# A change to a kernel

A Trainium2 kernel in raw Bass. Each change is traced through the code before it is run; then its result is given, and at the end why.

## The inputs

From the reference program:

~~~python
D_MODEL = 1024
BATCH = 1
SEQ = 2048
DEPTH = 1
GRID_W = 64
CTX_LEN = 256
MLA_HEADS = 8
MLA_Q_RANK = 256
MLA_KV_RANK = 128
MLA_NOPE = 64
MLA_ROPE = 32
MLA_V = 64
RET_HEADS = 8
RET_DK = 64
RET_DV = 64
RET_CHUNK = 128
N_EXPERTS = 16
EC_CAPACITY = 2
D_EXPERT = 768
Q_BLOCK = 128
ROPE_BASE = 10000.0
EPS = 1e-6
MIX_WIDTH = MLA_HEADS * MLA_V + RET_HEADS * RET_DV
IN_SIZES = (MLA_Q_RANK, MLA_KV_RANK, MLA_ROPE, RET_HEADS * RET_DK, RET_HEADS * RET_DK, RET_HEADS * RET_DV, RET_HEADS * RET_DV)
IN_SPLITS = tuple(int(s) for s in np.cumsum(IN_SIZES)[:-1])
D_IN = int(sum(IN_SIZES))
kernel_name = 'hybrid_mla_retention_ec_dit'
_drawn_inputs = setup_inputs
def setup_inputs(seed: int = 0) -> dict:
    key = jax.random.key(seed)
    ks = jax.random.split(key, 24)
    f32 = jnp.float32
    def nrm(k, shape, scale):
        return jax.random.normal(k, shape, f32) * scale
    def gain(k, shape):
        return 1.0 + 0.05 * jax.random.normal(k, shape, f32)
    L = DEPTH
    head_exp = 5.0 + jnp.arange(RET_HEADS, dtype=f32)
    return {
        'x': nrm(ks[0], (BATCH, SEQ, D_MODEL), 1.0),
        'c': nrm(ks[1], (BATCH, D_MODEL), 1.0),
        'ctx': nrm(ks[2], (BATCH, CTX_LEN, D_MODEL), 1.0),
        'c_ctx': nrm(ks[3], (D_MODEL,), 1.0),
        'w_ada': nrm(ks[4], (L, D_MODEL, 6 * D_MODEL), 0.5 * D_MODEL ** -0.5),
        'b_ada': nrm(ks[5], (L, 6 * D_MODEL), 0.02),
        'g_norm_mix': gain(ks[6], (L, D_MODEL)),
        'g_norm_ffn': gain(ks[7], (L, D_MODEL)),
        'w_in': nrm(ks[8], (L, D_MODEL, D_IN), D_MODEL ** -0.5),
        'g_q_lora': gain(ks[9], (L, MLA_Q_RANK)),
        'g_kv_lora': gain(ks[10], (L, MLA_KV_RANK)),
        'w_uq': nrm(ks[11], (L, MLA_Q_RANK, MLA_HEADS * (MLA_NOPE + MLA_ROPE)), MLA_Q_RANK ** -0.5),
        'w_ukv': nrm(ks[12], (L, MLA_KV_RANK, MLA_HEADS * (MLA_NOPE + MLA_V)), MLA_KV_RANK ** -0.5),
        'ret_exp_fwd': head_exp + 0.1 * jax.random.normal(ks[13], (L, RET_HEADS), f32),
        'ret_exp_bwd': head_exp + 0.1 * jax.random.normal(ks[14], (L, RET_HEADS), f32),
        'g_ret': gain(ks[15], (L, RET_HEADS * RET_DV)),
        'w_o': nrm(ks[16], (L, MIX_WIDTH, D_MODEL), MIX_WIDTH ** -0.5),
        'w_router': nrm(ks[17], (L, D_MODEL, N_EXPERTS), D_MODEL ** -0.5),
        'w_exp_gate': nrm(ks[18], (L, N_EXPERTS, D_MODEL, D_EXPERT), D_MODEL ** -0.5),
        'w_exp_up': nrm(ks[19], (L, N_EXPERTS, D_MODEL, D_EXPERT), D_MODEL ** -0.5),
        'w_exp_down': nrm(ks[20], (L, N_EXPERTS, D_EXPERT, D_MODEL), D_EXPERT ** -0.5),
        'g_final': gain(ks[21], (D_MODEL,)),
    }
def setup_inputs(seed=0):
    import zlib
    import numpy as np
    out = dict(_drawn_inputs(seed))
    spreads = {}
    factors = {'b_ada': 2.959,
     'g_norm_mix': 3.78,
     'g_norm_ffn': 4.962,
     'g_q_lora': 8.0,
     'g_kv_lora': 8.0,
     'w_uq': 3.123,
     'g_ret': 7.226}
    for name, (base, spread) in spreads.items():
        noise = np.random.default_rng([zlib.crc32(name.encode()), seed]).standard_normal(out[name].shape)
        drawn = base * np.exp(spread * noise) if base else spread * noise
        out[name] = __import__('jax').numpy.asarray(drawn.astype(out[name].dtype))
    for name, factor in factors.items():
        out[name] = (out[name] * factor).astype(out[name].dtype)
    return out
~~~

## The kernel

This version passes the check below. Parts that the changes do not touch are left out, as marked.

~~~python
import concourse.bass as bass
from concourse import mybir
from contextlib import ExitStack, contextmanager
F32 = mybir.dt.float32
U32 = mybir.dt.uint32
ALU = mybir.AluOpType
ACT = mybir.ActivationFunctionType
AX = mybir.AxisListType
P = 128
D = 1024
KD = D // P
SEQ, CTX = 2048, 256
TC, TM = CTX // P, SEQ // P
T = TC + TM
TOK = T * P
H = 8
NOPE, ROPE, DV = 64, 32, 64
DQ = NOPE + ROPE
QR, KVR = 256, 128
LAT = QR + KVR + ROPE
RW = 512
IN_PARTS = (slice(0, LAT), slice(LAT, LAT + RW), slice(LAT + RW, LAT + 2 * RW))
GRID_W = 64
ROPE_BASE = 10000.0
EPS = 1e-6
E, CAP, FE = 16, 2 * SEQ // 16, 768
# ... lines 27 to 31 left out
class Signal:
    def __init__(self, sem, per=1, lead=2, unit=1, start=None):
        self.sem, self.per, self.lead, self.unit = sem, per, lead, unit
        self.start = lead * per * unit if start is None else start
    def again(self, turns, per, unit=1):
        return Signal(self.sem, per, lead=0, unit=unit, start=self.value(turns - 1))
# ... lines 38 to 40 left out
    def wait(self, eng, turn, k=None):
        eng.wait_ge(self.sem, self.value(turn, k))
# ... lines 43 to 45 left out
class ParitySignal:
    def __init__(self, nc, ctx, name, n=1):
        self.n = n
        self.sems = [ctx.enter_context(nc.semaphore(f"{name}_{x}")) for x in ("even", "odd")]
    def wait(self, eng, turn, u):
        eng.wait_ge(self.sems[u], turn * (16 * self.n) + (2 - u) * 16 * self.n)
def signals(nc, ctx, stage, steps, dma=(), unprimed=()):
# ... lines 53 to 72 left out
class Settled:
    def __init__(self, nc, ctx):
        self.sem = ctx.enter_context(nc.semaphore("waits_settled"))
    def __call__(self, eng):
        eng.sem_inc(self.sem, 1)
def split_tensor(nc, ctx, name, shape):
    F32R = mybir.dt.float32r
    parts = ctx.enter_context(nc.sbuf_tensor(name, shape, F32R))
    size = 4
    for n in shape[1:]:
        size *= n
    whole = nc.alloc_sbuf_tensor_at(f"{name}_whole", shape, F32, offset=nc.sbuf_base - size)
    return parts, whole
# ... lines 86 to 101 left out
def load_project_weights(sp, ins, w, part, loaded):
    if part < 3:
        c = IN_PARTS[part]
        at = 0 if part == 0 else RW
        dst, src = w["in_whole"][:, 1, :, c], ins["w_in"][0].rearrange("(k p) n -> p k n", p=P)[:, :, c.start + at:c.stop + at]
    elif part == 3:
        dst, src = w["uq"][:, :, :], ins["w_uq"][0].rearrange("(k p) n -> p k n", p=P)
    else:
        ukv = ins["w_ukv"][0].rearrange("p (h c d) -> p h c d", h=H, c=2)
        dst, src = (w["k"], w["v"])[part - 4][:, :, :], ukv[:, :, part - 4, :]
    sp.dma_start(dst, src).then_inc(loaded[part + 1 if part < 3 else 0], 16)
def project(nc, ins, perm, scratch, weights, w_loaded, xt, rope, x_loaded, tables, sg, settled):
    with stage_semaphores(nc) as sem, ExitStack() as ctx:
        def sb(name, shape, dt=F32):
            return ctx.enter_context(nc.sbuf_tensor(name, shape, dt))
        w_in, w_uq, w_k, w_v = (weights[n] for n in ("in", "uq", "k", "v"))
# ... lines 118 to 125 left out
        krT = sb("kr_T", [ROPE, P])
        rterm = sb("ret_terms", [P, 2, RW])
        MW = 256
        MODS = 4 * D // MW
        mod_acc = sb("mod_sums", [P, MW])
# ... lines 131 to 134 left out
        w_qg = perm["w_qg"] = nc.alloc_sbuf_tensor_at("w_query_gate_whole", [P, 2, KD, RW], F32, offset=perm["w_qg_at"])
        mod_w = nc.alloc_sbuf_tensor_at("ada_rest", [P, 2, KD, MW], F32, offset=perm["w_qg_at"] + KD * RW * 4)
        hT, hT_whole = zip(*[split_tensor(nc, ctx, f"h_T{u}", [P, 2, KD, P]) for u in range(2)])
# ... lines 138 to 143 left out
        cos_m, sin_m = rope[:, :, 128:128 + ROPE], rope[:, :, 128 + ROPE:]
        rk, rv = (sb(f"ret_{n}_rows", [P, RW]) for n in "kv")
        kz = sb("k_zeta", [P, H, 2, 64])
        st = [sb(f"chunk_state{u}", [P, RW]) for u in range(2)]
        banks = [ctx.enter_context(nc.psum_tensor(f"bank{b}", [P, 512], F32)) for b in range(8)]
# ... lines 149 to 154 stand in the diff
        NCH = 4
        CW = 2 * D // NCH
        temps = [perm["w_qg_at"]]
# ... lines 158 to 174 left out
        acc = temp("decay_series", [P, 2 * H])
# ... lines 176 to 213 left out
        def _(sp):
            def load_x(row, u):
                sp.dma_start(xt[u][:, :], ins["x_all"][bass.ds(row, P), :]).then_inc(x_loaded.sems[u], 32)
            def load_tables(row, u):
                sp.dma_start(rope[:, u, :], ins["rope_tables"][bass.ds(row, P), :]).then_inc(tables.sems[u], 32)
            def store(t, ready, src, dst, stored):
# ... lines 220 to 228 stand in the diff
                sp.dma_start(mod_bias[0:1, u, :], ins["b_ada"][0:1, c]).then_inc(mod_loaded.sems[u], 32)
            def start_loads():
# ... lines 231 to 238 left out
                for r0, k, src in ((ROW_BADA, 48, ins["b_ada"]), (ROW_GMIX, 8, ins["g_norm_mix"]),
                                   (ROW_GFFN, 8, ins["g_norm_ffn"]), (ROW_GQ, 2, ins["g_q_lora"]),
                                   (ROW_GKV, 1, ins["g_kv_lora"])):
                    sp.dma_start(rows[r0:r0 + k, :], src.rearrange("o (j p) -> (o j) p", p=P)).then_inc(s_rows, 16)
# ... lines 243 to 253 left out
                for part in range(2, 6):
                    load_project_weights(sp, ins, weights, part, w_loaded)
            start_loads()
            sp.wait_ge(h_kept, 2)
            sp.dma_start(scratch["h"][0:P], kept).then_inc(sg["h_stored"].sem, 16)
            def turn(t, u, ahead, queries):
# ... lines 260 to 265 stand in the diff
                    load_x(row + 2 * P, u)
                if ahead:
# ... lines 268 to 270 left out
                    if queries:
                        sg["q_roped"].wait(sp, t - TC - 1)
                        settled(sp)
                    load_tables(row + P, 1 - u)
                if t0 == 1:
# ... lines 276 to 287 stand in the diff
                    sp.sem_inc(h_kept, 1)
                if ahead:
                    store(t + 1, "hT", hT_whole[1 - u][:, 1, :, :], scratch["h"][bass.ds(row + P, P)], "h_stored")
                store(t, "latT", krT[:, :], scratch["kT"][4, 0:ROPE, at], "kr_stored")
# ... lines 292 to 299 stand in the diff
                    sp.wait_ge(zero_state, 1)
                sg["state"].wait(sp, t - 1)
                settled(sp)
                store(t, "u_back", st[u][:, :], scratch["state"][at, :], "state_stored")
# ... lines 304 to 306 left out
            for n in ("kr_stored", "k_stored", "v_stored", "rk_stored", "rv_stored", "h_stored", "state_stored"):
                sg[n].wait(sp, T - 1)
            sg["q_stored"].wait(sp, TM - 1)
            sg["mod_stored"].wait(sp, MODS - 1)
        def xT(pe, t, u):
            sg["x_normed"].wait(pe, t)
            if not (isinstance(t, int) and t < TC + 2):
                sg["qT_rows"].wait(pe, t - TC - 2, 1)
# ... lines 315 to 423 left out
        def _(act):
# ... lines 425 to 449 left out
            def round_h(t, u):
                sg["z_psum"].wait(act, t - 2)
                for g in range(2):
                    k = slice(4 * g, 4 * g + 4)
                    sg["hT"].wait(act, t, 2 * g + 2)
                    act.activation(hT[u][:, 0, k, :], hT_whole[u][:, 1, k, :], ACT.Copy).then_inc(sg["h_rounded"].sem, 1)
# ... lines 456 to 537 left out
        def _(dve):
# ... lines 539 to 549 left out
                    dve.tensor_tensor(o, banks[5 + g][:, :].rearrange("p (k n) -> p k n", k=4), last(sc, P), ALU.mult).then_inc(sg["hT"].sem, 1)
                    sg["hT"].wait(dve, t, 2 * g + 1)
                    dve.tensor_tensor(o, o, last(sh, P), ALU.add).then_inc(sg["hT"].sem, 1)
            def rest(t, u):
# ... lines 554 to 560 left out
                    dve.tensor_tensor(hT[u][:, 1, k, :], hT_whole[u][:, 1, k, :], hT[u][:, 0, k, :].bitcast(F32), ALU.subtract).then_inc(sg["h_rest"].sem, 1)
            def rope_ret(t, u, bank, dst, scale, sig, stored):
                src = halves(banks[bank][:, :])
# ... lines 564 to 579 left out
                                             ALU.mult, ALU.add).then_inc(sg["mod_sums"].sem, 1)
# ... lines 581 to 677 left out
            def fold_modulation():
# ... lines 679 to 684 left out
                for w, t0, t1 in ((1, 0, TC), (0, TC, T)):
                    dve.tensor_copy(perm["tile_scale"][:, t0:t1, :], mid(perm["modcols"][:, w, 8:16], t1 - t0)).then_inc(s_fold, 1)
                    dve.tensor_copy(perm["tile_shift"][:, t0:t1, :], mid(perm["modcols"][:, w, 0:8], t1 - t0)).then_inc(s_fold, 1)
# ... lines 688 to 703 left out
            rest(0, 0)
            dve.wait_ge(s_dec_a, 14)
            dve.memset(st[0][0:64, :], 0.0).then_inc(zero_state, 1)
            dve.memset(mod_bias[:, :, :], 0.0).then_inc(zero_state, 1)
            dve.wait_ge(zero_state, 2)
# ... lines 709 to 715 stand in the diff
        F32R = mybir.dt.float32r
        w_hi = sb("w_query_gate_hi", [P, 2, KD, RW], F32R)
# ... lines 718 to 723 stand in the diff
        rk = [sb(f"chunk_k{u}", [P, RW]) for u in range(2)]
        rv = [sb(f"chunk_v{u}", [P, RW]) for u in range(2)]
        back = [sb(f"chunk_back{u}", [P, RW]) for u in range(2)]
        rq = sb("chunk_q", [P, RW])
        gate = sb("chunk_gate", [P, RW])
# ... lines 729 to 742 left out
        gret = sb("g_ret_rows", [P, RW])
        banks = [ctx.enter_context(nc.psum_tensor(f"rbank{b}", [P, 512], F32)) for b in range(8)]
# ... lines 745 to 751 stand in the diff
        b = slice(64, P)
        def heads(ap):
# ... lines 754 to 760 left out
        def _(sp):
            def load_h(row, u):
                sp.dma_start(hT_whole[u][:, 1, :, :], scratch["h"][bass.ds(row, P)]).then_inc(h_loaded.sems[u], 32)
                sp.dma_start(rope[:, u, :], ins["rope_tables"][bass.ds(row, P), :]).then_inc(h_loaded.sems[u], 32)
            def load_k(row, u):
                sp.dma_start(rk[u][:, :], scratch["rk"][bass.ds(row, P), :]).then_inc(kb_loaded.sems[u], 32)
            def load_back(row, u):
                sp.dma_start(back[u][b, :], scratch["state"][bass.ds(row + 64, 64), :]).then_inc(kb_loaded.sems[u], 32)
# ... lines 769 to 781 stand in the diff
            first_carry.wait(sp, 0, 2)
            load_back(top, 1)
            def turn(r, u, first, ahead):
                row = (T - 3) * P - r * P
                if ahead == 2:
# ... lines 787 to 794 left out
                    load_k(row, u)
                    load_back(row + P, u)
# ... lines 797 to 802 stand in the diff
            pool.memset(power[:, :], -0.5).then_inc(power_set.sem, 1)
            power_set.wait(pool, 0)
# ... lines 805 to 826 left out
            power_of(TM - 1)
        @block.tensor
        def _(pe):
            def z(r, u, bank, part, first):
                for k in range(KD):
# ... lines 832 to 842 stand in the diff
                sg["gate"].wait(pe, r - 1)
                z(r, u, 1, 1, first)
# ... lines 845 to 899 left out
        def _(act):
            def evacuate_kq(r):
                sg["s_psum"].wait(act, r - 1)
                for bank, dst in ((0, kTs), (1, qTs)):
                    sg["chunk_T"].wait(act, r, bank + 1)
                    act.activation(dst[:, :, :].rearrange("p a n -> p (a n)"), banks[2 + bank][:, :], ACT.Copy).then_inc(sg["chunk_kqT"].sem, 1)
# ... lines 906 to 914 left out
            def store(r):
                sg["y_T"].wait(act, r)
                act.activation(mixT[:, :, bass.ds((TM - 1) * P - r * P, P)], banks[7][:, :].rearrange("p (a n) -> p a n", a=4), ACT.Copy).then_inc(sg["mix_stored"].sem, 1)
            def round_h(r, u):
                h_loaded.wait(act, r, u)
                sg["z_psum"].wait(act, r - 2)
                act.activation(hT[u][:, 0, :, :], hT_whole[u][:, 1, :, :], ACT.Copy).then_inc(sg["h_rounded"].sem, 1)
# ... lines 922 to 925 left out
            def turn(r, u, first, ahead):
# ... lines 927 to 931 left out
                    store(r - 1)
                if ahead == 2:
# ... lines 934 to 945 stand in the diff
            store(TM - 1)
        @block.vector
        def _(dve):
            def split(part):
                for k in range(KD):
                    w_rounded.wait(dve, 0, part * KD + k + 1)
                    dve.tensor_tensor(w_lo[:, part, k, :], w_whole[:, part, k, :], w_hi[:, part, k, :].bitcast(F32), ALU.subtract).then_inc(w_rest.sem, 1)
            def rest_h(r, u):
                sg["h_rounded"].wait(dve, r)
                dve.tensor_tensor(hT[u][:, 1, :, :], hT_whole[u][:, 1, :, :], hT[u][:, 0, :, :].bitcast(F32), ALU.subtract).then_inc(sg["h_rest"].sem, 1)
            def rope_q(r, u):
                sig = sg["ret_q"]
                h_loaded.wait(dve, r, u)
                sg["z_psum"].wait(dve, r, 1)
                src = heads(banks[0][:, :])
                x, y = (heads(rterm[:, j, :]) for j in range(2))
                dve.tensor_tensor(x, src, mid(cos_r[:, u, :], H), ALU.mult).then_inc(sig.sem, 1)
                for half in range(2):
                    o = slice(half * 32, half * 32 + 32)
                    s = slice(32 - half * 32, 64 - half * 32)
                    dve.tensor_tensor(y[:, :, o], src[:, :, s], mid(sin_r[:, u, o], H), ALU.mult).then_inc(sig.sem, 1)
# ... lines 967 to 1009 left out
            def turn(r, u, first, ahead):
# ... lines 1011 to 1016 left out
                    next_carry(r + 1, 1 - u)
                if ahead == 2:
# ... lines 1019 to 1029 stand in the diff
            context_loaded.wait(dve, 0)
            dve.tensor_tensor(carry[0][b, :], btmp[b, :], back[1][b, :], ALU.add).then_inc(first_carry.sem, 1)
            first_carry.wait(dve, 0, 2)
            dve.sem_inc(sg["carry"].sem, 1)
            carry_decayed(0, 0)
# ... lines 1035 to 1040 stand in the diff
    "y_psum": 1, "y_mean": 1, "y_centred": 1, "y_squared": 1, "y_var": 3, "y_rows": 2, "y_T": 1, "mix_stored": 1,
    "carry": 1, "b_decayed": 1,
# ... lines 1043 to 1055 stand in the diff
            self.sums = places.enter_context(nc.sbuf_tensor("first_sums", [2 * H, P], F32))
            self.end = nc.sbuf_base
        self.x_loaded, self.att_loaded = ParitySignal(nc, ctx, "x_again_loaded"), ParitySignal(nc, ctx, "att_tile_loaded")
        self.inv_loaded = ParitySignal(nc, ctx, "att_inverse_loaded", 2)
        self.sums_loaded = ctx.enter_context(nc.semaphore("att_sums_moved"))
    def place(self, n):
        return slice(n % 2 * 512, n % 2 * 512 + 512), slice(n // 2 * 4, n // 2 * 4 + 4)
    def load_w_o(self, sp, g):
        for n in (2 * g, 2 * g + 1):
            c, k = self.place(n)
            sp.dma_start(self.w_o_whole[:, 1, k, c], self.ins["w_o"][0].rearrange("(k p) n -> p k n", p=P)[:, k, c]).then_inc(self.w_loaded[n].sem, 16)
    def load_x(self, sp, row, u):
        sp.dma_start(self.xt[u][:, :], self.ins["x_all"][bass.ds(row, P), :]).then_inc(self.x_loaded.sems[u], 32)
    def load_att(self, sp, token, u):
        sp.dma_start(self.mt_whole[u][:, 1, 0:self.KH, :], self.scratch["attT"].rearrange("(k p) n -> p k n", p=P)[:, :, bass.ds(token, P)]).then_inc(self.att_loaded.sems[u], 32)
    def load_inverse(self, sp, src, token, u):
        for w in range(2):
            heads = src.rearrange("(o k w) n -> w o k n", o=1, w=2)[w, :, :, bass.ds(token, P)]
            sp.dma_start(self.inv[u][64 * w:64 * w + 64, :, :], heads.to_broadcast([64, self.KH, P])).then_inc(self.inv_loaded.sems[u], 32)
# ... lines 1075 to 1089 left out
    def round_w_o(self, act, n):
        c, k = self.place(n)
        act.wait_ge(self.w_loaded[n].sem, self.w_loaded[n].start + 16)
# ... lines 1093 to 1110 left out
    def rest_mix(self, pool, m):
        for n, whole in self.tile_parts(m):
# ... lines 1113 to 1119 stand in the diff
    BLOCKS = H * NB
    G = 3
    GROUPS = T // G
    PAIRS = T // 2
    HELD = 8
    PAIRS_LATER = [n for n in range(1, PAIRS - 1) if n != HELD // 2]
# ... lines 1126 to 1156 stand in the diff
                turn(b // (2 * NB), b % (2 * NB), b, b < BLOCKS - 1)
        THIRD = TOK // 3
        def thirds(u, n):
            c = slice(n * THIRD, (n + 1) * THIRD)
            return (kT[u], k_whole[u], c), (qT[u], q_whole[u], slice(c.start, min(c.stop, SEQ)))
# ... lines 1162 to 1178 left out
        def _(sp):
            def load_kq(head, u):
                for dst, src in ((k_whole[u][0:NOPE, 1, :], scratch["kT_heads"][bass.ds(head, 1), :, :].rearrange("o d n -> (o d) n")),
                                 (k_whole[u][NOPE:DQ, 1, :], scratch["krT"]),
                                 (q_whole[u][:, 1, :], scratch["qT"][bass.ds(head, 1), :, CTX:].rearrange("o d n -> (o d) n"))):
                    sp.dma_start(dst, src).then_inc(kq_loaded.sems[u], 32)
            def load_v(head, u):
                v = scratch["v"].rearrange("(t p) (h d) -> p t h d", p=P, h=H)[:, :, bass.ds(head, 1), :].rearrange("p t o d -> p t (o d)")
                sp.dma_start(v1[u][:, :, :], v).then_inc(v_loaded.sems[u], 32)
            def store(head, n, b):
                sg["raw"].wait(sp, b)
                settled(sp)
                for half in range(2):
                    q = n * QB + half * HB
# ... lines 1193 to 1201 stand in the diff
                if j == NB - 2 and final_pair(pair):
                    sg["s_psum"].wait(sp, b + 1)
# ... lines 1204 to 1221 left out
        def _(pool):
            def split(head, u, n):
                for i, (x, whole, c) in enumerate(thirds(u, n)):
                    sg["rounded"].wait(pool, head, 2 * n + i + 1)
                    pool.tensor_tensor(x[:, 1, c], whole[:, 1, c], x[:, 0, c].bitcast(F32), ALU.subtract).then_inc(sg["rest"].sem, 1)
            def turn(pair, j, b, more):
# ... lines 1228 to 1233 left out
                pool.tensor_tensor(a[:, :, :], p[:, 0:G, :], p[:, G:2 * G, :], ALU.add).then_inc(sg["summed"].sem, 1)
# ... lines 1235 to 1243 left out
        def _(pe):
# ... lines 1245 to 1287 left out
            def turn(pair, j, b, more):
                nxt = (j + 1) % (2 * NB)
                u, nu = j // NB % 2, nxt // NB % 2
                if more:
                    if nxt % NB == 0:
                        head_ready(pair * 2 + 1 if nxt == NB else pair * 2 + 2, nu)
                    for kt in range(T):
                        score(nu, nxt % NB, b + 1, kt)
# ... lines 1296 to 1302 stand in the diff
                        m = weighted(u, j, b, g, range(2, G))
                    else:
                        m = weighted(u, j, b, g)
# ... lines 1306 to 1314 stand in the diff
            pe.wait_ge(ones_set, 1)
            v_loaded.wait(pe, 0, 0)
            loop(pe, turn)
            ps, p = banks[5 + (BLOCKS - 1) % 2], sc[(BLOCKS - 1) % 2]
            for kt in range(T):
# ... lines 1320 to 1324 left out
        def _(act):
            def split(head, u, n):
                kq_loaded.wait(act, head, u)
                for x, whole, c in thirds(u, n):
                    act.activation(x[:, 0, c], whole[:, 1, c], ACT.Copy).then_inc(sg["rounded"].sem, 1)
            def copy_scores(j, b, first, end):
                for kt in range(first, end):
                    if kt % G == 0:
                        sg["summed"].wait(act, b - 2, max(kt // G, 1))
                    sg["s_psum"].wait(act, b, kt + 1)
                    act.activation(sc[j % 2][:, kt, :], banks[S_BANKS[kt % 4]][:, :], ACT.Copy).then_inc(sg["scores"].sem, 1)
# ... lines 1336 to 1372 left out
        def _(dve):
# ... lines 1374 to 1376 left out
                    dve.tensor_tensor(x[:, 1, c], whole[:, 1, c], x[:, 0, c].bitcast(F32), ALU.subtract).then_inc(sg["rest"].sem, 1)
# ... lines 1378 to 1403 left out
            def shift(j, b, g):
                x = sc[j % 2][:, g * G:(g + 1) * G, :]
                sg["max_psum"].wait(dve, b)
                dve.tensor_tensor(x, x, mid(banks[4], G), ALU.subtract).then_inc(sg["shifted"].sem, 1)
# ... lines 1408 to 1427 left out
ATTENTION_STEPS = {"rounded": 6, "rest": 6, "s_psum": 18, "scores": 18, "max_keys": 10, "max_T": 1, "max_rep": 1,
                   "max_psum": 1, "shifted": 6, "probs": 6, "out_psum": 1, "out_stored": 3}
ATTENTION_STEPS_AGAIN = {"summed": ("q_psum", 5), "valued": ("q_rows", 1), "raw": ("q_roped", 1)}
ATTENTION_DMAS = ("out_stored",)
def mix_out(nc, ins, perm, scratch, sg, first, settled):
# ... lines 1433 to 1440 stand in the diff
        xn = sb("x2_normed", [P, D])
        xs = sb("x2_scaled", [P, D])
        ffn_rows = sb("ffn_rows", [P, 2, D])
        g_ffn = sb("g_ffn_rows", [P, D])
        ga1 = sb("ga1_rows", [P, D])
# ... lines 1446 to 1451 left out
        banks = [ctx.enter_context(nc.psum_tensor(f"obank{b}", [P, 512], F32)) for b in range(7)]
        x_loaded, att_loaded, inv_loaded = first.x_loaded, first.att_loaded, first.inv_loaded
        r_loaded = ctx.enter_context(nc.semaphore("w_router_loaded"))
# ... lines 1455 to 1461 stand in the diff
            for u in range(2):
                turn(u, u, u, True)
            for m in range(2, TM):
                turn(m, m % 2, 2, m < TM - 2)
        @block.sync
        def _(sp):
            sp.dma_start(all_sums[:, :], scratch["att_sum"].rearrange("h (t n) -> (h t) n", n=P)).then_inc(first.sums_loaded, 16)
            sp.dma_start(ga1[:, :], scratch["mod_rows"][:, 0:D].partition_broadcast(P)).then_inc(r_loaded, 16)
            sp.dma_start(ffn_rows[:, :, :].rearrange("p j d -> p (j d)"), scratch["mod_rows"][:, D:3 * D].partition_broadcast(P)).then_inc(r_loaded, 16)
# ... lines 1471 to 1476 left out
            def turn(m, u, behind, ahead):
# ... lines 1478 to 1486 left out
                sp.dma_start(scratch["acc"][bass.ds(m * P, P), :], x2[u][:, :]).then_inc(sg["x2_stored"].sem, 16)
# ... lines 1488 to 1491 left out
                sp.dma_start(scratch["xn2"][bass.ds(m * P, P), :], xn[:, :]).then_inc(sg["xn_stored"].sem, 16)
# ... lines 1493 to 1641 left out
def experts(nc, ins, perm, scratch, out, sg, d_loaded, settled):
    Y_BANKS = (3, 4, 5, 2)
    BITS = 30
    with ExitStack() as ctx:
        def sb(name, shape, dt=F32):
            return ctx.enter_context(nc.sbuf_tensor(name, shape, dt))
        BF16 = mybir.dt.bfloat16
        F32R = mybir.dt.float32r
        M = TM
# ... lines 1651 to 1691 left out
        rest = sb("gate_rest", [P, E, M])
# ... lines 1693 to 1709 left out
        banks = [ctx.enter_context(nc.psum_tensor(f"ebank{b}", [P, 512], F32)) for b in range(8)]
# ... lines 1711 to 2214 left out
def program(nc, ins, out, stages=9, dbg=None):
    with ExitStack() as ctx:
        def sb(name, shape, dt=F32):
            return ctx.enter_context(nc.sbuf_tensor(name, shape, dt))
        def dram(name, shape):
            return nc.dram_tensor(name, shape, F32).ap()
        perm = {
            "ident": sb("ident", [P, P]),
            "eps": sb("eps", [P, 1]),
            "cols": sb("shared_cols", [P, N_SHARED_ROWS]),
            "modcols": sb("mod_cols", [P, 2, 16]),
            "csilu": sb("ada_csilu", [P, KD, 2]),
            "ones": sb("ones_column", [P, 1]),
        }
        scratch = {
            "qT": dram("scratch_qT", [H, DQ, TOK]),
            "kT": dram("scratch_kT", [5, P, TOK]),
            "mod_rows": dram("scratch_mod_rows", [1, 4 * D]),
            "attT": dram("scratch_attT", [H * DV, SEQ]),
            "att_inv": dram("scratch_att_inv", [H, SEQ]),
# ... lines 2235 to 2246 left out
        mix_at = (nc.sbuf_usable_end - KD // 2 * SEQ * 4) // 32 * 32
# ... lines 2248 to 2250 left out
        reten = signals(nc, ctx, "ret", RETENTION_STEPS)
        atten = signals(nc, ctx, "att", ATTENTION_STEPS, ATTENTION_DMAS)
        settled = Settled(nc, ctx)
        perm["w_qg_loaded"] = [ctx.enter_context(nc.semaphore(f"w_{n}_loaded")) for n in ("query", "gate")]
# ... lines 2255 to 2260 stand in the diff
            perm["zeta"] = msb("zeta", [P, 2 * H])
            perm["xi"] = msb("xi", [P, 2 * H])
            perm["dchunk"] = msb("decay_chunk", [P, H])
            perm["decay"] = msb("decay_T", [P, H, P])
            perm["tile_scale"] = msb("tile_scale", [P, T, KD])
            perm["tile_shift"] = msb("tile_shift", [P, T, KD])
            with ExitStack() as projection:
                weights = {n: projection.enter_context(nc.sbuf_tensor(f"w_{n}_sb", shape, F32)) for n, shape in
                           (("uq", [P, 2, H * DQ]), ("k", [P, H, NOPE]), ("v", [P, H, DV]))}
                weights["in"], weights["in_whole"] = split_tensor(nc, projection, "w_in_sb", [P, 2, KD, LAT + 2 * RW])
                w_loaded = [projection.enter_context(nc.semaphore(f"proj_weights_loaded{n}")) for n in range(4)]
                xt = [projection.enter_context(nc.sbuf_tensor(f"x_tile{u}", [P, D], F32)) for u in range(2)]
                rope = projection.enter_context(nc.sbuf_tensor("rope_rows", [P, 2, 2 * 64 + 2 * ROPE], F32))
                x_loaded, tables = (ParitySignal(nc, projection, n) for n in ("x_loaded", "tables_loaded"))
                project(nc, ins, perm, scratch, weights, w_loaded, xt, rope, x_loaded, tables, proj, settled)
            if stages >= 2:
# ... lines 2277 to 2290 stand in the diff
            d_loaded = [proj[old].again(T, 1) for old in PROJECT_DMAS[:6]]
            experts(nc, ins, perm, scratch, out, expt, d_loaded, settled)
        if dbg is not None:
            with nc.semaphore("dbgs") as ds_, nc.Block() as blk:
# ... lines 2295 to 2301 left out
def shape_constants():
# ... lines 2303 to 2309 left out
    def rope(dim):
# ... lines 2311 to 2313 left out
        row, col = (n // GRID_W).astype(np.float32), (n % GRID_W).astype(np.float32)
# ... lines 2315 to 2333 left out
def kernel(**inputs):
# ... lines 2335 to 2340 left out
    ins = {n[3:]: nc.dram_tensor(n, a.shape, mybir.dt.from_np(a.dtype), kind="ExternalInput").ap()
# ... lines 2342 to 2346 left out
~~~

## The check

Each version is built for the chip and then run in the instruction-level simulator with its race detector on. The run must end, and the outputs must be finite and agree with the reference within bounds. A version can fail by a data race, a semaphore race, a deadlock, NaN or inf, wrong values, a read of memory that it has not written, or a refusal by the build. The simulator fills memory that was never written with NaN and refuses most reads of bytes that still belong to an earlier tile.

## Change 1, to the kernel above

~~~diff
--- before.py
+++ after.py
@@ -149,6 +149,8 @@
         mod_loaded = ParitySignal(nc, ctx, "ada_rest_loaded", 2)
         zero_state = sem("zero_state")
         h_kept = sem("first_h_kept")
+        perm["last_h"] = hT
+        assert KD * MW == KD // 2 * RW and (T - 2) % 2 == 0
         kept = kz[:, :, :, :].rearrange("p h w d -> p (h w d)").rearrange("p (k n) -> p k n", k=KD)
         w_rounded = sem("w_in_rounded")
         w_rest = sem("w_in_rest")
@@ -220,9 +222,9 @@
                 sg[ready].wait(sp, t)
                 settled(sp)
                 sp.dma_start(dst, src).then_inc(sg[stored].sem, 16)
-            def load_query_gate(j):
+            def load_query_gate(j, k):
                 c = LAT + 3 * RW * j
-                sp.dma_start(w_qg[:, j, :, :], ins["w_in"][0].rearrange("(k p) n -> p k n", p=P)[:, :, c:c + RW]).then_inc(perm["w_qg_loaded"][j], 16)
+                sp.dma_start(w_qg[:, j, k, :], ins["w_in"][0].rearrange("(k p) n -> p k n", p=P)[:, k, c:c + RW]).then_inc(perm["w_qg_loaded"][j], 16)
             def load_mod(col, u):
                 c = bass.ds(col, MW)
                 sp.dma_start(mod_w[:, u, :, :], ins["w_ada"][0].rearrange("(p k) n -> p k n", k=KD)[:, :, c]).then_inc(mod_loaded.sems[u], 32)
@@ -260,6 +262,9 @@
                 t0 = t if isinstance(t, int) else None
                 row = t * P
                 at = bass.ds(row, P)
+                if t0 == T - 1:
+                    sg["mod_sums"].wait(sp, t - TC - 1)
+                    load_query_gate(1, slice(0, KD // 2))
                 if ahead == 2:
                     sg["x_normed"].wait(sp, t)
                     settled(sp)
@@ -276,12 +281,14 @@
                     sp.wait_ge(zero_state, 2)
                     for w in range(2):
                         load_mod(2 * D + w * MW, w)
-                    load_query_gate(0)
+                    load_query_gate(0, slice(0, KD))
                 if queries:
                     sg["mod_sums"].wait(sp, t - TC)
                     settled(sp)
                     if ahead == 2:
                         load_mod(t * MW + 2 * D, u)
+                    if t0 == T - 1:
+                        load_query_gate(1, slice(KD // 2, KD))
                 store(t, "ret_k", rk[:, :], scratch["rk"][at, :], "rk_stored")
                 if t0 == 0:
                     sg["h_stored"].wait(sp, 0)
@@ -292,8 +299,6 @@
                 store(t, "ret_v", rv[:, :], scratch["rv"][at, :], "rv_stored")
                 if queries:
                     store(t - TC, "mod_row", mod_row[:, :], scratch["mod_rows"][0:1, bass.ds(t * MW - TC * MW, MW)], "mod_stored")
-                if t0 == T - 1:
-                    load_query_gate(1)
                 store(t, "k_rows", k_sb[:, :, :], scratch["kT"][0:4, :, at].rearrange("a p n -> p a n"), "k_stored")
                 store(t, "v_rows", v_sb[:, :], scratch["v"][at, :], "v_stored")
                 if t0 == 0:
@@ -709,7 +714,7 @@
             for part in (1, 2):
                 rest_w(part)
             loop(dve, turn)
-def retention(nc, ins, perm, scratch, sg, once, settled):
+def retention(nc, ins, perm, scratch, sg, once, make_early, settled):
     with ExitStack() as ctx:
         def sb(name, shape, dt=F32):
             return ctx.enter_context(nc.sbuf_tensor(name, shape, dt))
@@ -718,6 +723,9 @@
         w_lo = nc.alloc_sbuf_tensor_at("w_query_gate_lo", [P, 2, KD, RW], F32R, offset=perm["w_qg_at"])
         w_whole = perm["w_qg"]
         hT, hT_whole = zip(*[split_tensor(nc, ctx, f"chunk_h_T{u}", [P, 2, KD, P]) for u in range(2)])
+        last_h = perm["last_h"]
+        def h_parts(r):
+            return hT[r % 2] if r > 1 else last_h[1 - r]
         rope = sb("chunk_rope_rows", [P, 2, 2 * 64 + 2 * ROPE])
         cos_r, sin_r = rope[:, :, 0:64], rope[:, :, 64:128]
         rterm = sb("q_terms", [P, 2, RW])
@@ -745,7 +753,8 @@
         h_loaded, kb_loaded, vs_loaded = (ParitySignal(nc, ctx, n, 2) for n in ("chunk_h_loaded", "chunk_k_loaded", "chunk_v_loaded"))
         gret_loaded, power_set, context_loaded, first_carry, w_rounded, w_rest = (
             once[n] for n in ("g_ret_loaded", "power_set", "context_loaded", "first_carry", "w_rounded", "w_rest"))
-        assert nc.sbuf_base <= perm["w_qg_at"], (nc.sbuf_base, perm["w_qg_at"])
+        early = make_early(nc.sbuf_base)
+        assert early.end <= perm["w_qg_at"], (early.end, perm["w_qg_at"])
         assert perm["w_qg_at"] + KD * 2 * RW * 4 <= perm["mix_at"], (perm["w_qg_at"], perm["mix_at"])
         block = ctx.enter_context(nc.Block())
         mixT = perm["mixT"]
@@ -769,13 +778,16 @@
             def load_v(row, u):
                 sp.dma_start(rv[u][:, :], scratch["rv"][bass.ds(row, P), :]).then_inc(vs_loaded.sems[u], 32)
                 sp.dma_start(carry[u][0:64, :], scratch["state"][bass.ds(row, 64), :]).then_inc(vs_loaded.sems[u], 32)
+            def load_rope(row, u):
+                for c in (slice(0, 2 * 64), slice(2 * 64, 2 * 64 + 2 * ROPE)):
+                    sp.dma_start(rope[:, u, c], ins["rope_tables"][bass.ds(row, P), c]).then_inc(h_loaded.sems[u], 32)
             top = (T - 1) * P
-            load_h(top, 0)
+            load_rope(top, 0)
             load_back(P, 0)
             sp.dma_start(back[1][b, :], scratch["state"][64:128, :]).then_inc(context_loaded.sem, 16)
             load_k(top, 0)
             load_v(top, 0)
-            load_h(top - P, 1)
+            load_rope(top - P, 1)
             load_k(top - P, 1)
             load_v(top - P, 1)
             sp.dma_start(gret[:, :], ins["g_ret"].partition_broadcast(P)).then_inc(gret_loaded.sem, 16)
@@ -797,6 +809,8 @@
                     sg["y_psum"].wait(sp, r)
                     settled(sp)
                     load_v(row, u)
+                if r == TM - 3:
+                    early.load(sp)
             loop(sp, turn)
         @block.gpsimd
         def _(pool):
@@ -832,11 +846,12 @@
                     if first:
                         w_rest.wait(pe, 0, part * KD + k + 1)
                     for i, (hp, wp) in enumerate(((0, w_hi), (0, w_lo), (1, w_hi))):
-                        m = pe.matmul(banks[bank][:, :], hT[u][:, hp, k, :], wp[:, part, k, :],
+                        m = pe.matmul(banks[bank][:, :], h_parts(r)[:, hp, k, :], wp[:, part, k, :],
                                       start=(k == 0 and i == 0), stop=(k == KD - 1 and i == 2))
                 m.then_inc(sg["z_psum"].sem, 1)
             def z_query(r, u, first=False):
-                sg["h_rest"].wait(pe, r)
+                if r > 1:
+                    sg["h_rest"].wait(pe, r)
                 sg["ret_q"].wait(pe, r - 1)
                 z(r, u, 0, 0, first)
             def z_gate(r, u, first=False):
@@ -934,12 +949,11 @@
                     round_h(r + 2, u)
                 if ahead:
                     gate_exp(r + 1)
-            round_h(0, 0)
+            act.sem_inc(sg["h_rounded"].sem, 2)
             for part in range(2):
-                act.wait_ge(perm["w_qg_loaded"][part], 16)
+                act.wait_ge(perm["w_qg_loaded"][part], 16 + 16 * part)
                 for k in range(KD):
                     act.activation(w_hi[:, part, k, :], w_whole[:, part, k, :], ACT.Copy).then_inc(w_rounded.sem, 1)
-            round_h(1, 1)
             gate_exp(0)
             loop(act, turn)
             square(TM - 1)
@@ -1019,11 +1033,10 @@
                     rest_h(r + 2, u)
                 if ahead:
                     gate_rows(r + 1)
-            rest_h(0, 0)
+            dve.sem_inc(sg["h_rest"].sem, 2)
             split(0)
             split(1)
             rope_q(0, 0)
-            rest_h(1, 1)
             kb_loaded.wait(dve, 0, 0)
             dve.tensor_tensor(heads(btmp[b, :]), heads(back[0][b, :]), last(perm["dchunk"][b, :], 64), ALU.mult).then_inc(first_carry.sem, 1)
             first_carry.wait(dve, 0, 1)
@@ -1035,6 +1048,7 @@
             gate_rows(0)
             loop(dve, turn)
             out_rows(TM - 1)
+        return early
 RETENTION_STEPS = {
     "h_rounded": 1, "h_rest": 1, "z_psum": 2, "ret_q": 4, "gate_exp": 1, "gate": 3,
     "chunk_T": 4, "q_xi": 2, "gate_gain": 1, "chunk_kqT": 2, "chunk_qxT": 2, "s_psum": 2, "scores_decayed": 2,
@@ -1043,13 +1057,28 @@
 }
 RETENTION_ONCE = {"power_set": ("mod_row", 1), "first_carry": ("mod_psum", 2), "w_rounded": ("h_rounded", 16), "w_rest": ("h_rest", 16)}
 RETENTION_ONCE_DMAS = {"g_ret_loaded": "q_stored", "context_loaded": "state_stored"}
+class HeadEarly:
+    def __init__(self, nc, ctx, scratch, free_from):
+        self.scratch = scratch
+        self.at = free_from - TOK * 4
+        self.k = nc.alloc_sbuf_tensor_at("early_kT", [DQ, TOK], F32, offset=free_from)
+        self.q = nc.alloc_sbuf_tensor_at("early_qT", [DQ, SEQ], F32, offset=free_from + TOK * 4 + SEQ * 4)
+        self.end = free_from + TOK * 4 + 2 * SEQ * 4
+        self.kq_loaded = ParitySignal(nc, ctx, "head_kq_loaded", 3)
+    def load(self, sp):
+        for dst, src in ((self.k[0:NOPE, :], self.scratch["kT_heads"][bass.ds(0, 1), :, :].rearrange("o d n -> (o d) n")),
+                         (self.k[NOPE:DQ, :], self.scratch["krT"]),
+                         (self.q[:, :], self.scratch["qT"][bass.ds(0, 1), :, CTX:].rearrange("o d n -> (o d) n"))):
+            sp.dma_start(dst, src).then_inc(self.kq_loaded.sems[0], 32)
 class MixFirst:
-    def __init__(self, nc, ctx, ins, perm, scratch, sg, w_loaded, settled):
+    def __init__(self, nc, ctx, ins, perm, scratch, sg, w_loaded, raw_at, settled):
         KH = KD // 2
         self.ins, self.perm, self.scratch, self.sg, self.w_loaded, self.settled, self.KH = ins, perm, scratch, sg, w_loaded, settled, KH
         with ExitStack() as places:
+            places.enter_context(nc.sbuf_tensor("below_readied", [P, (raw_at - KD * D * 4 - nc.sbuf_base) // 4], F32))
             self.at = nc.sbuf_base
             self.w_o, self.w_o_whole = split_tensor(nc, places, "w_o_sb", [P, 2, KD, D])
+            self.raw_end = nc.sbuf_base
             self.mt, self.mt_whole = zip(*[split_tensor(nc, places, f"mix_tile{u}", [P, 2, KD, P]) for u in range(2)])
             self.xt = [places.enter_context(nc.sbuf_tensor(f"x_again{u}", [P, D], F32)) for u in range(2)]
             self.inv = [places.enter_context(nc.sbuf_tensor(f"att_inverse{u}", [P, KH, P], F32)) for u in range(2)]
@@ -1113,7 +1142,7 @@
             k = slice(n * self.KH, (n + 1) * self.KH)
             self.sg["mix_rounded"].wait(pool, m, n + 1)
             pool.tensor_tensor(self.mt[m % 2][:, 1, k, :], whole, self.mt[m % 2][:, 0, k, :].bitcast(F32), ALU.subtract).then_inc(self.sg["mix_rest"].sem, 1)
-def attention(nc, ins, perm, scratch, sg, first, settled):
+def attention(nc, perm, scratch, sg, early, first, settled):
     NB, QB = SEQ // 512, 512
     HB = QB // 2
     S_BANKS = (0, 1, 2, 7)
@@ -1126,31 +1155,32 @@
     with ExitStack() as ctx:
         def sb(name, shape, dt=F32):
             return ctx.enter_context(nc.sbuf_tensor(name, shape, dt))
-        at = nc.sbuf_base
+        sc1 = sb("scores1", [P, T, QB])
+        qT1, q_whole1 = split_tensor(nc, ctx, "head_qT1", [DQ, 2, SEQ])
+        acc = [sb(f"prob_sums{u}", [P, G, QB]) for u in range(2)]
+        sb("below_w_o", [P, (first.at - nc.sbuf_base) // 4])
         kT1, k_whole1 = split_tensor(nc, ctx, "head_kT1", [DQ, 2, TOK])
         v1 = [sb(f"head_v{u}", [P, T, DV]) for u in range(2)]
         mx = sb("score_max", [P, QB])
         mq = sb("max_cols", [P, 4])
         o_sb = sb("out_and_sums", [P, HB + P])
         ones = sb("ones_32", [P, 32])
-        sb("below_w_o", [P, (at + 2 * KD * D * 4 // 2 - nc.sbuf_base) // 4])
+        sb("below_early", [P, (early.at - nc.sbuf_base) // 4])
         kT0, k_whole0 = split_tensor(nc, ctx, "head_kT0", [DQ, 2, TOK])
         qT0, q_whole0 = split_tensor(nc, ctx, "head_qT0", [DQ, 2, SEQ])
+        held_end = nc.sbuf_base
         sc0 = sb("scores0", [P, T, QB])
-        held_end = nc.sbuf_base
-        sc1 = sb("scores1", [P, T, QB])
-        qT1, q_whole1 = split_tensor(nc, ctx, "head_qT1", [DQ, 2, SEQ])
+        free_end = nc.sbuf_base
         kT, k_whole, qT, q_whole, sc = (kT0, kT1), (k_whole0, k_whole1), (qT0, qT1), (q_whole0, q_whole1), (sc0, sc1)
-        acc = [sb(f"prob_sums{u}", [P, G, QB]) for u in range(2)]
         held = ctx.enter_context(nc.psum_tensor("score_banks", [P, 2, QB], F32))
         low = [held[:, 0, :], held[:, 1, :], ctx.enter_context(nc.psum_tensor("abank2", [P, 512], F32))]
         mx_psum = ctx.enter_context(nc.psum_tensor("max_bank", [P, 2, QB], F32))
         banks = [*low, mx_psum[:, 0, :], mx_psum[:, 1, :],
                  *[ctx.enter_context(nc.psum_tensor(f"abank{b}", [P, 512], F32)) for b in range(5, 8)]]
-        kq_loaded, v_loaded = ParitySignal(nc, ctx, "head_kq_loaded", 3), ParitySignal(nc, ctx, "head_v_loaded")
+        kq_loaded, v_loaded = early.kq_loaded, ParitySignal(nc, ctx, "head_v_loaded")
         ones_set = ctx.enter_context(nc.semaphore("ones_set"))
         assert nc.sbuf_base <= perm["mix_at"], (nc.sbuf_base, perm["mix_at"])
-        assert first.at == at and first.end <= held_end
+        assert first.at + KD * D * 4 == early.at and first.raw_end <= held_end and first.end <= free_end
         block = ctx.enter_context(nc.Block())
         def loop(eng, turn):
             for b in range(BLOCKS):
@@ -1193,9 +1223,9 @@
                     sp.dma_start(scratch["attT"][bass.ds(head * DV, DV), q:q + HB], o_sb[64 * half:64 * half + 64, 0:HB]).then_inc(sg["out_stored"].sem, 16)
                 q = scratch["att_sum"][bass.ds(head, 1), n * QB:(n + 1) * QB].rearrange("o (c n) -> (o c) n", c=4)
                 sp.dma_start(q, o_sb[0:P:32, HB:]).then_inc(sg["out_stored"].sem, 16)
-            for u in range(2):
-                load_kq(u, u)
-                load_v(u, u)
+            load_v(0, 0)
+            load_kq(1, 1)
+            load_v(1, 1)
             def turn(pair, j, b, more):
                 if has_before(pair, j):
                     store(pair * 2 + ((j - 1) // NB), (j - 1) % NB, b - 1)
@@ -1296,7 +1326,7 @@
                         if kt == HELD + 3 and has_before(pair, j):
                             prob_sum((j - 1) % 2, b - 1)
                 for g in range(GROUPS):
-                    if more and g == 3:
+                    if more and g == 4:
                         max_rows(b + 1)
                         weighted(u, j, b, g, range(2))
                         max_spread(b + 1)
@@ -1306,9 +1336,10 @@
                     if not more and g == 0:
                         prob_sum((j - 1) % 2, b - 1)
                 m.then_inc(sg["valued"].sem, 1)
-            sg["rounded"].wait(pe, 0)
-            sg["rest"].wait(pe, 0)
             for kt in range(T):
+                if kt % (T // 3) == 0:
+                    sg["rounded"].wait(pe, 0, 2 * (kt * 3 // T) + 2)
+                    sg["rest"].wait(pe, 0, 2 * (kt * 3 // T) + 2)
                 score(0, 0, 0, kt)
             max_rows(0)
             max_spread(0)
@@ -1433,8 +1464,6 @@
     with ExitStack() as ctx:
         def sb(name, shape, dt=F32):
             return ctx.enter_context(nc.sbuf_tensor(name, shape, dt))
-        assert nc.sbuf_base == first.at
-        sb("readied", [P, (first.end - first.at) // 4])
         w_o, mt, mt_whole, xt, inv, KH = first.w_o, first.mt, first.mt_whole, first.xt, first.inv, first.KH
         w_r = sb("w_router_sb", [P, KD, E])
         x2 = [sb(f"x2_tile{u}", [P, D]) for u in range(2)]
@@ -1455,7 +1484,7 @@
         power = sb("x2_minus_half", [P, 1])
         power_set = ctx.enter_context(nc.semaphore("x2_minus_half_set"))
         ffn_folded = ctx.enter_context(nc.semaphore("ffn_rows_folded"))
-        assert nc.sbuf_base <= perm["mix_at"], nc.sbuf_base
+        assert nc.sbuf_base <= first.at and first.end <= perm["mix_at"], (nc.sbuf_base, first.at)
         block = ctx.enter_context(nc.Block())
         aff, mixT = perm["aff"], perm["mixT"]
         def loop(eng, turn):
@@ -2255,6 +2284,7 @@
         mixo = signals(nc, ctx, "mix", MIX_OUT_STEPS, MIX_OUT_DMAS)
         expt = signals(nc, ctx, "exp", EXPERT_STEPS, EXPERT_DMAS, unprimed=EXPERT_DMAS)
         prime_all(nc, [proj, reten, atten, mixo, expt])
+        bridge = ctx.enter_context(ExitStack())
         with ExitStack() as mixer:
             def msb(name, shape):
                 return mixer.enter_context(nc.sbuf_tensor(name, shape, F32))
@@ -2277,14 +2307,14 @@
                 turns = {"state_stored": T, "h_rounded": T, "h_rest": T}
                 once = {n: proj[old].again(turns.get(old, TM), per) for n, (old, per) in RETENTION_ONCE.items()}
                 once.update({n: proj[old].again(turns.get(old, TM), 1, 16) for n, old in RETENTION_ONCE_DMAS.items()})
-                retention(nc, ins, perm, scratch, reten, once, settled)
+                early = retention(nc, ins, perm, scratch, reten, once, lambda at: HeadEarly(nc, bridge, scratch, at), settled)
         perm["aff"] = sb("affinities", [P, E, TM])
-        with ExitStack() as bridge:
+        with bridge:
             mixo.update({n: proj[old].again(T, per) for n, (old, per) in MIX_OUT_STEPS_AGAIN.items()})
             w_o_loaded = [proj[old].again(T, 1) for old in ("z_latent", "k_psum", "v_psum", "u_psum")]
-            first = MixFirst(nc, bridge, ins, perm, scratch, mixo, w_o_loaded, settled)
+            first = MixFirst(nc, bridge, ins, perm, scratch, mixo, w_o_loaded, early.at, settled)
             atten.update({n: proj[old].again(TM, per) for n, (old, per) in ATTENTION_STEPS_AGAIN.items()})
-            attention(nc, ins, perm, scratch, atten, first, settled)
+            attention(nc, perm, scratch, atten, early, first, settled)
             mix_out(nc, ins, perm, scratch, mixo, first, settled)
         if stages >= 5:
             expt.update({n: proj[old].again(T, per) for n, (old, per) in EXPERT_STEPS_AGAIN.items()})
~~~

### Trace

1. Hunks in order.
 - Project: publishes `perm["last_h"] = hT`; `load_query_gate(j, k)` takes a slice of k; the gate weights load in two halves at turn T-1, over `mod_w`.
 - Retention: `h_parts`, `make_early`, `load_rope` for the first two tiles, `early.load` at r == 13, no rounding or rest of h for r = 0 and 1, `sem_inc` by 2 in their place, wait `16 + 16 * part`.
 - `HeadEarly`: k and q of head 0, and `head_kq_loaded`.
 - `MixFirst`: filler below `w_o`, `raw_end`.
 - Attention: SBUF order, head 0 not loaded, g == 4, waits by thirds.
 - mix_out: filler gone, new assert. Program: `bridge` opened earlier.

2. Gate halves. `w_qg[:, 1]` starts at w_qg_at + 8·512·4 = +16384. `mod_w` starts there too; each `mod_w[:, u]` is 8·256·4 = 8192 bytes, which is 4·512·4, half of the gate. So k 0..3 lie over `mod_w[:, 0]` and k 4..7 over `mod_w[:, 1]`. Modulation n runs in turn n+2, parity u = t % 2. The last user of u=0 is turn 16 (n=14). The first half waits `mod_sums` at 17-2-1 = 14; the second follows the wait at 15. The last `load_mod` is issued in turn 15 for n=15, u=1, and its reader finishes before `mod_sums` 15. Does the early wait deadlock? Turn 16 already waited for `mod_sums` 14 on sp. Closed.

3. Counts. Part 0 gets one DMA of 16, part 1 gets two, 32. ACT waits 16 and 32, the full totals. Closed.

4. last_h. Tile 17 has u=1, tile 16 has u=0. r=0 is tile 17, read as `last_h[1]`; r=1 is tile 16, read as `last_h[0]`. Part 0 is `round_h`'s output, part 1 is `rest`'s `subtract`; both were needed by project's own matmuls and are finished before the retention block. The h store precedes the in-place rest. Shape [P, 2, KD, P] fits `h_parts(r)[:, hp, k, :]`. Closed for contents.

5. Do retention tiles lie over last_h? Project allocates first uq 6144, k and v 2048 each, w_in 2·8·1440·4 = 92160, x tiles 8192, rope 1536: 112128 bytes above the mixer tiles, and then at least krT 512, rterm 4096 and mod_acc 1024 before hT. So hT starts at least 117760 bytes above the mixer's end, which is more than 5 KiB up. The tiles that retention takes with `sb` and `split_tensor` start at that same mixer end and must end by w_qg_at - 25600, since `early.end <= perm["w_qg_at"]` with 9216 + 16384; `w_lo` lies on the bytes of `w_qg`, which project holds beside hT. With about 208 KiB usable, `mix_at` is near 180224 and `w_qg_at` at most near 147456, so these tiles end by about 121856, below hT's start at no less than about 124200 once about 6.5 KB of mixer and permanent tiles are counted. No overlap. The early tiles may overlap last_h; step 7 takes that up.

6. Semaphores of the skipped work. `h_rounded` and `h_rest` are per 1: primed 2, plus 2 from `sem_inc`, then r=2 gives 5, which is value(2). Increments come from the same engine as before. PE skips `h_rest` for r ≤ 1, and PE's z(0) still waits `w_rest`. `round_h(2, 0)` writes hT[0], which nothing read earlier. Rope: `load_rope` posts 32 + 32 = 64 on `h_loaded.sems[u]`; `wait(turn 0, u 0)` is 64, `wait(1, 1)` is 32 + 32 = 64. At r=2 one more pair gives 128 = 2·32 + 64. Columns 0:128 and 128:192 cover the rope rows. Could the next load of rope now pass early, because `h_rest` is satisfied at once? The load also overwrites rope, read by `rope_q` after `z_psum`; its wait is in left-out lines, and `h_rest` never ordered that read even before. The first reader `rope_q(0, 0)` keeps its own `h_loaded` wait. No fault in printed lines.

7. early.load at r == 13 on sp. It follows `sg["y_psum"].wait(sp, r)`; PE finishes matmuls in program order, so z of r=0 and 1 is long past and last_h may be overwritten. Sources kT_heads, krT and qT were drained by project's closing waits for `k_stored`, `kr_stored`, `q_stored`. Is r an int at 13? The retention loop is left out; `r > 1` in `h_parts` needs the same.

8. Addresses. at = free_from - 9216. `k_whole0[:, 1]` is at + 9216 = free_from: early.k. qT0 starts at free_from + 9216; its part 1 is 8192 further: early.q. Partitions 0..63, 64..95 match. `kq_loaded.sems[0]` gets 3·32 = 96, and wait(0, 0) is 2·48 = 96. Head 1 on sems[1] gets 96, wait(1, 1) = 48 + 48 = 96. Closed. Each later head adds 96 on its own parity.

9. Attention layout. kT1 18432, v1 9216, mx 2048, mq 16, o_sb 1536, ones 128 sum to 31376 of the 32768 below early.at; filler positive. raw_end = early.at + 32768 ≤ held_end = early.at + 34816. first.end adds 16384 + 8192 + 4096 + 512 = 29184: 61952 ≤ 71680. Below: sc1 36864, qT1 16384, acc 12288 = 65536 must fit under first.at; the total depends on left-out retention tiles, so it cannot be formed. Likewise free_end = free_from + 62464 against mix_at. Relative to w_o, the tiles kT1, kT0, qT0, sc0 sit where they did, so w_o, mt, xt and inv meet the same victims as before. The low tiles sc1, qT1, acc are now outside first's range.

10. Does anything in attention's opening overwrite early k or q? kT0 and qT0 part 1 get the in-place rest only, after `rounded`; sc0 lies above. Nothing else.

11. Waits by thirds. `thirds` yields kT then qT, two per third of 768 columns; kt = 0, 6, 12 wait k = 2, 4, 6. kt·128 for 0..5 lies inside third 0, query block 0 is columns 0..511, in third 0. `rounded` comes from ACT in order. `rest` is incremented by both Pool (`split`) and DVE. If both served head 0 at once, `rest` ≥ 2 could be met by another third, and a semaphore race would follow. The calls are left out; one engine for all of head 0 makes it exact. This stays open.

12. g == 4: `max_rows(b + 1)` comes after weighted(b, 3). banks[4] is overwritten by `max_spread(b + 1)` only after all shifts of b, so shifts of b do not need max of b+1. Probabilities of group 3 follow shift 3, so nothing printed makes it wait for the later maximum. ACT and DVE order is left out; no cycle is shown.

13. mix_out. Its tiles now start at the base below first.at, guarded by `nc.sbuf_base <= first.at`; first's tiles stay unreserved above it and nothing is allocated there. `with bridge:` on an already entered ExitStack closes it once; the outer stack then finds it empty. The two semaphores of `head_kq_loaded` live from retention to mix_out, which leaves DMA counts intact across the blocks.

14. No fault is shown. The riskiest new access is PE's read of last_h, closed by the project's finished rest, by the bound in `early.end <= perm["w_qg_at"]` and by `y_psum.wait(sp, r)` before the early load. What remains is the shared `rest` count and the unseen space total. The forecast is a pass.

Verdict before the run: it passes the check (chance of passing: 74 in 100).

### Result

The version read memory that it had not written, or went out of bounds.

~~~text
RuntimeError: Attempt to read data for sbuf tensor head_kT0_whole_9087 (id: 137) accessed memory that's potentially conflicting with
  - early_kT_5805 (line 1064, 
~~~

## Trying a fix

The message says that a read through `head_kT0_whole_9087` (id 137) met bytes tied to `early_kT_5805`, allocated at line 1064, the `self.k` line; the rest of the message is cut. `early.load` writes head 0 through `self.k`, at `free_from`. `k_whole0[:, 1]` starts at `early.at` + 9216, which is also `free_from`, but `split_tensor` makes it a separate tensor. ACT's `split` reads that second tensor, which never wrote the bytes. Equal addresses, as in step 8, do not pass ownership on. The change set this off by replacing `load_kq(0, 0)`. The repair must write and read head 0 through one tensor. Allocating the two-part tensor in `HeadEarly` keeps every `[:, 1, c]` index valid, also for `load_kq`. `self.q` and `q_whole0` have the same slip at 17408 bytes past `free_from`.

~~~diff
--- before.py
+++ after.py
@@ -1062,12 +1062,12 @@
         self.scratch = scratch
         self.at = free_from - TOK * 4
-        self.k = nc.alloc_sbuf_tensor_at("early_kT", [DQ, TOK], F32, offset=free_from)
-        self.q = nc.alloc_sbuf_tensor_at("early_qT", [DQ, SEQ], F32, offset=free_from + TOK * 4 + SEQ * 4)
+        self.k = nc.alloc_sbuf_tensor_at("early_kT", [DQ, 2, TOK], F32, offset=self.at)
+        self.q = nc.alloc_sbuf_tensor_at("early_qT", [DQ, 2, SEQ], F32, offset=free_from + TOK * 4)
         self.end = free_from + TOK * 4 + 2 * SEQ * 4
         self.kq_loaded = ParitySignal(nc, ctx, "head_kq_loaded", 3)
     def load(self, sp):
-        for dst, src in ((self.k[0:NOPE, :], self.scratch["kT_heads"][bass.ds(0, 1), :, :].rearrange("o d n -> (o d) n")),
-                         (self.k[NOPE:DQ, :], self.scratch["krT"]),
-                         (self.q[:, :], self.scratch["qT"][bass.ds(0, 1), :, CTX:].rearrange("o d n -> (o d) n"))):
+        for dst, src in ((self.k[0:NOPE, 1, :], self.scratch["kT_heads"][bass.ds(0, 1), :, :].rearrange("o d n -> (o d) n")),
+                         (self.k[NOPE:DQ, 1, :], self.scratch["krT"]),
+                         (self.q[:, 1, :], self.scratch["qT"][bass.ds(0, 1), :, CTX:].rearrange("o d n -> (o d) n"))):
             sp.dma_start(dst, src).then_inc(self.kq_loaded.sems[0], 32)
 class MixFirst:
@@ -1167,6 +1167,7 @@
         ones = sb("ones_32", [P, 32])
         sb("below_early", [P, (early.at - nc.sbuf_base) // 4])
-        kT0, k_whole0 = split_tensor(nc, ctx, "head_kT0", [DQ, 2, TOK])
-        qT0, q_whole0 = split_tensor(nc, ctx, "head_qT0", [DQ, 2, SEQ])
+        kT0 = sb("head_kT0", [DQ, 2, TOK], mybir.dt.float32r)
+        qT0 = sb("head_qT0", [DQ, 2, SEQ], mybir.dt.float32r)
+        k_whole0, q_whole0 = early.k, early.q
         held_end = nc.sbuf_base
         sc0 = sb("scores0", [P, T, QB])
~~~

Head 0 is now written and read through `early.k` and `early.q`, as `w_qg` already is across two blocks. The loaded bytes, the count of 96 and every space total stay as they were. `early.k` nominally covers 9216 bytes of retention tiles, but only its part 1 is accessed. A fault hidden behind the first stays possible, chiefly in the `rest` count by thirds, whose callers are left out. A pass is likelier than not. Chance of passing: 82 in 100.

The patched version passed the check.

The patched version passed, which bears out the cause. It was not run on a chip. The patch only quiets the check: the same bytes are loaded to the same addresses and read behind the same waits as before, and only the tensors that name them differ. No order is added and the early load stays, so nothing of the change is given up. The q half was mended in the same run, so that run does not prove it alone. The waits by thirds drew no objection.

## Why change 1 failed

The deciding rule comes from the check's own text: most reads of bytes that still belong to an earlier tile are refused, whatever address both tensors share. Before the change `load_kq(u, u)` loaded head 0 through `k_whole[u]` and `q_whole[u]`, the same tensors that ACT's `split` read.

By the printed arithmetic the intended bytes lie at the address read, and `kq_loaded.wait(act, head, u)` waits for the whole count, so this read would likely not harm a chip.

On a chip. Only the checker objects to this; by the code and the pages no harm to the result on a chip follows (not run).

The trace in hindsight. Step 8 went wrong. It checked the address, the partitions and the count of 96, and wrote "Closed", without asking through which tensor the bytes had been written. The printed lines answer that: `early.load` writes through `self.k` and `self.q`, while attention made its own tensors with `split_tensor`.

Step 10 asked only whether anything overwrites early k or q, which left the ownership of those bytes unasked. Step 14's "No fault is shown" was therefore false. It ranked the read of `last_h` as the riskiest access; that access keeps its original tensor objects, whereas the k and q hand-over did not.

Step 9's sum of 31376 and step 8's semaphore values recount correctly.

The doubt left open in step 11, a shared `rest` count, concerns waits that the patch leaves as they are; the patched version passed with them.

To carry over. When a change loads data in one stage for a later stage to read, check that the reader uses the same tensor object as the writer; for most reads a matching address does not satisfy this checker when the bytes were last written through another tensor.
